# Transformer layer: two half-step feed-forwards, windowed and differential attention, gated merge

A Trainium2 kernel in Tile, and a series of changes to it. Each change is traced through the code, then its result is given.

Each matrix product splits its fp32 operands into a rounded high part and a remainder and sums matmuls of the parts in PSUM, three in `mm3` and two in attention; the large projections also use a seven-product Strassen scheme in `strassen_t` and `project_v`. The first PSUM pool covers the first feed-forward and the projections of q, k, v and gates into dram tiles, the second runs both attention branches as interleaved generator jobs, and the third merges the branches, applies `w_o` and runs the second feed-forward. The large SBUF tiles come from one pool whose tags `big`, `raw`, `w`, `f`, `t` and `gain` each have a fixed number of slots. A tile takes its slot at its first write and gives it back after its last access, and Tile derives the waits between accesses of a tile from its recorded reads and writes.

## The inputs

The reference program's inputs, by name, type and shape:

~~~text
x: float32 [1, 1024, 1024]
ffn1_norm: float32 [1, 1024]
ffn1_w_in: float32 [1, 1024, 5632]
ffn1_w_out: float32 [1, 2816, 1024]
mix_norm: float32 [1, 1024]
w_mix_in: float32 [1, 1024, 5120]
b_gate: float32 [1, 2048]
rel_bias_a: float32 [1, 8, 257]
lambda_q1: float32 [1, 64]
lambda_k1: float32 [1, 64]
lambda_q2: float32 [1, 64]
lambda_k2: float32 [1, 64]
subln_g: float32 [1, 128]
t5_bias: float32 [4, 32]
w_branch_a: float32 [1, 512, 1024]
w_branch_b: float32 [1, 512, 1024]
w_o: float32 [1, 1024, 1024]
ffn2_norm: float32 [1, 1024]
ffn2_w_in: float32 [1, 1024, 5632]
ffn2_w_out: float32 [1, 2816, 1024]
final_norm: float32 [1024]
~~~

## The kernel

This version passes the check below.

~~~python
import math
from contextlib import ExitStack
import concourse.bass as bass
import concourse.tile as tile
from concourse import mybir
from concourse.masks import make_identity
from concourse._compat import with_exitstack
F32 = mybir.dt.float32
F32R = mybir.dt.float32r
AF = mybir.ActivationFunctionType
ALU = mybir.AluOpType
PSUM = bass.MemoryType.PSUM
DRAM = bass.MemoryType.DRAM
P = 128
S = 1024
D = 1024
NT = S // P
KT = D // P
HALF = 512
FF = 2816
NF = FF // P
A_HEADS, A_DIM = 8, 64
B_HEADS, B_DIM = 4, 64
REL_CLIP = 128
EPS = 1e-6
BIG = 1e30
LAMBDA_INIT = 0.8 - 0.6 * math.exp(0.0)
QA, KA, VA, QB, KB, VB, GATE = 0, 512, 1024, 1536, 2048, 2560, 3072
T5_RUNS = [
    (-1023, -91, 15), (-90, -64, 14), (-63, -46, 13), (-45, -32, 12),
    (-31, -23, 11), (-22, -16, 10), (-15, -12, 9), (-11, -8, 8),
    (-7, -7, 7), (-6, -6, 6), (-5, -5, 5), (-4, -4, 4), (-3, -3, 3),
    (-2, -2, 2), (-1, -1, 1), (0, 0, 0), (1, 1, 17), (2, 2, 18), (3, 3, 19),
    (4, 4, 20), (5, 5, 21), (6, 6, 22), (7, 7, 23), (8, 11, 24),
    (12, 15, 25), (16, 22, 26), (23, 31, 27), (32, 45, 28), (46, 128, 29),
]
RAW, WU, TF, TT = 5, 20, 10, 4
WA = 640
EA = 768
WB = 1024
EB = 1152
@with_exitstack
def hybrid_layer_kernel(ctx, tc, x, ffn1_norm, ffn1_w_in, ffn1_w_out, mix_norm, w_mix_in,
                        b_gate, rel_bias_a, lambda_q1, lambda_k1, lambda_q2, lambda_k2,
                        subln_g, t5_bias, w_branch_a, w_branch_b, w_o, ffn2_norm,
                        ffn2_w_in, ffn2_w_out, final_norm, out):
    nc = tc.nc
    x, out = x[0], out[0]
    w_mix = w_mix_in[0]
    const = ctx.enter_context(tc.tile_pool(name="const", bufs=1))
    small = ctx.enter_context(tc.tile_pool(name="small", bufs=4))
    sb = ctx.enter_context(tc.tile_pool(name="sb", bufs=1))
    dram = ctx.enter_context(tc.tile_pool(name="dram", bufs=1, space=DRAM))
    def big(shape, name, dtype=F32R):
        return sb.tile(shape, dtype, tag="big", bufs=14, name=name)
    def raw_tile(shape, name="raw", dtype=F32):
        return sb.tile(shape, dtype, tag="raw", bufs=RAW, name=name)
    def unit(shape, name="unit"):
        return sb.tile(shape, F32R, tag="w", bufs=WU, name=name)
    def temp(shape, name="temp"):
        return sb.tile(shape, F32, tag="f", bufs=TF, name=name)
    def wtemp(shape, name, dtype=F32):
        return sb.tile(shape, dtype, tag="t", bufs=TT, name=name)
    def branch_unit(shape, name):
        return wtemp(shape, name, F32R)
    ident = const.tile([P, P], F32, name="ident")
    make_identity(nc, ident)
    neg_half = const.tile([P, 1], F32, name="neg_half")
    nc.vector.memset(neg_half, -0.5)
    def split(src, hi, lo, scale=None, on_pool=False):
        if scale is None:
            nc.scalar.copy(out=hi, in_=src)
        else:
            nc.scalar.activation(out=hi, in_=src, func=AF.Copy, scale=scale)
        h = hi.bitcast(F32)
        if scale is None:
            (nc.gpsimd if on_pool else nc.vector).tensor_tensor(out=lo, in0=src, in1=h, op=ALU.subtract)
        else:
            nc.vector.scalar_tensor_tensor(out=lo, in0=src, scalar=scale, in1=h,
                                           op0=ALU.mult, op1=ALU.subtract)
    def split_units(src, make=unit):
        hi, lo = (make(list(src.shape), n) for n in ("whi", "wlo"))
        split(src, hi, lo)
        return hi, lo
    def add(out_, a, b, op=ALU.add):
        nc.vector.tensor_tensor(out=out_, in0=a, in1=b, op=op)
    def w_cols(w, c0, n, k0=0, nk=KT):
        return w.rearrange("(k p) f -> p k f", p=P)[:, k0:k0 + nk, c0:c0 + n]
    def load(src, tile_):
        nc.sync.dma_start(out=tile_, in_=src)
        return tile_
    def move(eng, dst, src):
        eng.dma_start(out=dst.bitcast(F32), in_=src.bitcast(F32))
    def mm3(ps, a, b, first, last):
        nc.tensor.matmul(ps, a[0], b[0], start=first, stop=False)
        nc.tensor.matmul(ps, a[0], b[1], start=False, stop=False)
        nc.tensor.matmul(ps, a[1], b[0], start=False, stop=last)
    def load_gain(g):
        t = sb.tile([P, D], F32, tag="gain", bufs=1, name="gain")
        nc.scalar.dma_start(out=t, in_=g.partition_broadcast(P))
        return t
    def rstd_of(ssq, n):
        v = small.tile([P, 1], F32, tag="v", name="v")
        nc.vector.tensor_scalar(out=v, in0=ssq, scalar1=1.0 / n, scalar2=EPS,
                                op0=ALU.mult, op1=ALU.add)
        r = small.tile([P, 1], F32, tag="r", name="r")
        nc.gpsimd.tensor_tensor(out=r, in0=v, in1=neg_half, op=ALU.pow)
        return r
    def rms_row(xt, gain, dst, on_pool):
        ssq = small.tile([P, 2], F32, tag="ssq", name="ssq")
        halves = [slice(d * HALF, (d + 1) * HALF) for d in range(2)]
        for d, c in enumerate(halves):
            nc.scalar.activation(out=dst[d], in_=xt[:, c], func=AF.Square, accum_out=ssq[:, d:d + 1])
        nc.vector.tensor_tensor(out=ssq[:, 0:1], in0=ssq[:, 0:1], in1=ssq[:, 1:2], op=ALU.add)
        r = rstd_of(ssq[:, 0:1], D)
        for d, c in enumerate(halves):
            if on_pool:
                nc.scalar.activation(out=dst[d], in_=xt[:, c], func=AF.Copy, scale=r)
                nc.gpsimd.tensor_tensor(out=dst[d], in0=dst[d], in1=gain[:, c], op=ALU.mult)
            else:
                nc.vector.scalar_tensor_tensor(out=dst[d], in0=xt[:, c], scalar=r, in1=gain[:, c],
                                               op0=ALU.mult, op1=ALU.mult)
    PRODUCTS = (("A11", "B11"), ("A12", "B21"), ("S1", "T1"), ("S2", "T2"),
                ("S3", "T3"), ("S4", "B22"), ("A22", "N4"))
    U_OPS = tuple(a for a, _ in PRODUCTS)
    def new_u():
        return {n: tuple(big([P, 4, HALF], f"{n}{c}") for c in "hl") for n in U_OPS}
    def norm_pair(pr, xt, gain, u, ps, on_pool=True):
        xn = []
        for h in range(2):
            n = [temp([P, HALF], "xn") for _ in range(2)]
            rms_row(xt[h], gain, n, on_pool and pr < 3)
            xn.append(n)
        c = slice(pr * P, (pr + 1) * P)
        def block(h, d):
            tr = ps.tile([P, 4, P], F32, tag="tr", bufs=2, name="tr")
            for k in range(4):
                nc.tensor.transpose(tr[:, k, :], xn[h][d][:, k * P:(k + 1) * P], ident)
            return tr
        def put(name, src, on_pool=False):
            hi, lo = u[name]
            split(src, hi[:, :, c], lo[:, :, c], on_pool=on_pool)
        a21 = temp([P, 4, P], "a21")
        nc.scalar.copy(out=a21, in_=block(1, 0))
        a22 = block(1, 1)
        s1 = temp([P, 4, P], "s1")
        add(s1, a22, a21)
        put("A22", a22)
        a11 = block(0, 0)
        put("A11", a11)
        s2, s3, s4 = (temp([P, 4, P], f"s{n}") for n in (2, 3, 4))
        add(s2, s1, a11, ALU.subtract)
        add(s3, a11, a21, ALU.subtract)
        a12 = block(0, 1)
        put("A12", a12)
        add(s4, a12, s2, ALU.subtract)
        for n, s in (("S1", s1), ("S2", s2), ("S4", s4), ("S3", s3)):
            put(n, s, n in ("S4", "S3"))
    def weight_ops(blocks, shape):
        t = {}
        def diff(name, a, b):
            t[name] = wtemp(shape, name)
            add(t[name], a, b, ALU.subtract)
            return t[name]
        def get(name):
            if name == "T1":
                diff("T1", blocks["B12"], blocks["B11"])
            elif name == "T2":
                diff("T2", blocks["B22"], t["T1"])
            elif name == "T3":
                diff("T3", blocks["B22"], blocks["B12"])
            elif name == "N4":
                diff("N4", blocks["B21"], t["T2"])
            return split_units(t[name] if name in t else blocks[name])
        return get
    class Combine:
        def __init__(self, ps, shape, sink):
            self.ps, self.shape, self.sink, self.held = ps, shape, sink, {}
        def acc(self):
            n = math.prod(self.shape[1:])
            full = self.ps.tile([P, HALF], F32, tag="mm", bufs=6, name="prod")[:, :n]
            return full if len(self.shape) == 2 else full.rearrange("p (a b) -> p a b", a=self.shape[1])
        def after(self, m, p):
            h = self.held
            if m == 0:
                h["u"] = temp(self.shape, "u")
                nc.scalar.copy(out=h["u"], in_=p)
            elif m == 1:
                c11 = temp(self.shape, "c11")
                add(c11, p, h["u"])
                self.sink(0, 0, c11)
            elif m == 2:
                h["p5"] = p
            elif m == 3:
                add(h["u"], p, h["u"])
                h["c12"] = temp(self.shape, "c12")
                add(h["c12"], h["p5"], h["u"])
            elif m == 4:
                add(h["u"], p, h["u"])
                c22 = temp(self.shape, "c22")
                add(c22, h["p5"], h["u"])
                self.sink(1, 1, c22)
            elif m == 5:
                add(h["c12"], p, h["c12"])
                self.sink(0, 1, h["c12"])
            else:
                add(h["u"], p, h["u"])
                self.sink(1, 0, h["u"])
    def strassen_t(w, c1, c2, u, ps, make_sink, pieces=1):
        r1, r2 = (load(w_cols(w, c, P), raw_tile([P, KT, P])) for c in (c1, c2))
        get = weight_ops({"B11": r1[:, :4], "B21": r1[:, 4:], "B12": r2[:, :4], "B22": r2[:, 4:]},
                         [P, 4, P])
        n = HALF // pieces
        ops = {}
        for piece in range(pieces):
            c = slice(piece * n, (piece + 1) * n)
            ch = Combine(ps, [P, n], make_sink(piece * n, n))
            for m, (an, bn) in enumerate(PRODUCTS):
                if piece == 0:
                    ops[bn] = get(bn)
                acc = ch.acc()
                for k in range(4):
                    mm3(acc, [v[:, k, :] for v in ops[bn]], [v[:, k, c] for v in u[an]], k == 0, k == 3)
                ch.after(m, acc)
    def ffn_in(w_in, u, ps, h_d, extra=None):
        for j in range(NF):
            if j == 3 and extra:
                extra(ps)
            def make_sink(c0, n, j=j):
                keep = {}
                def sink(th, blk, ap):
                    if blk == 0:
                        nc.scalar.activation(out=ap, in_=ap, func=AF.Silu)
                    keep[th, blk] = ap
                    if (th, 0) in keep and (th, 1) in keep:
                        h = keep[th, 1]
                        nc.vector.tensor_tensor(out=h, in0=h, in1=keep[th, 0], op=ALU.mult)
                        nc.sync.dma_start(out=h_d[j][:, th * HALF + c0:th * HALF + c0 + n], in_=h)
                return sink
            strassen_t(w_in, j * P, FF + j * P, u, ps, make_sink, 2 if j == 0 else 1)
    def ffn_out(w_out, h_d, x_src, x_part, ps, finish):
        xu = [big([P, 2, D], "x", F32) for _ in range(NT // 2)]
        xs = [xu[t // 2][:, t % 2, :] for t in range(NT)]
        for t in range(NT):
            nc.scalar.dma_start(out=xs[t], in_=x_src[t])
        for g in range(NF // 2):
            last = g == NF // 2 - 1
            hs, ws = [], []
            for j in (2 * g, 2 * g + 1):
                hr = load(h_d[j], raw_tile([P, S]))
                wr = load(w_out[j * P:(j + 1) * P, :], raw_tile([P, D]))
                hs.append([split_units(hr[:, c * HALF:(c + 1) * HALF]) for c in range(2)])
                ws.append([split_units(wr[:, c * HALF:(c + 1) * HALF]) for c in range(2)])
            for t in ([4, 0, 5, 1, 6, 2, 7, 3] if last else range(NT)):
                xt = xs[t]
                if last:
                    xt = load(x_part[t], raw_tile([P, D], "xt"))
                tc_ = slice((t % 4) * P, (t % 4 + 1) * P)
                for dh in range(2):
                    c = slice(dh * HALF, (dh + 1) * HALF)
                    po = ps.tile([P, HALF], F32, tag="mm", bufs=6, name="po")
                    for n in range(2):
                        mm3(po, [v[:, tc_] for v in hs[n][t // 4]], ws[n][dh], n == 0, n == 1)
                    nc.vector.scalar_tensor_tensor(out=xt[:, c], in0=po, scalar=0.5, in1=xt[:, c],
                                                   op0=ALU.mult, op1=ALU.add)
                if last:
                    finish(t, xt)
                elif g == NF // 2 - 2:
                    nc.sync.dma_start(out=x_part[t], in_=xt)
    def drams(n, shape, name, dtype=F32):
        return [dram.tile(shape, dtype, name=f"{name}{i}") for i in range(n)]
    h_d = drams(NF, [P, S], "h")
    x_part = drams(NT, [P, D], "xp")
    x_mid = drams(NT, [P, D], "xm")
    x_mix = drams(NT, [P, D], "xx")
    q_d = drams(8, [2, P, S], "q", F32R)
    k_d = drams(8, [2, P, S], "k", F32R)
    v_d = drams(2, [S, 2 * HALF], "v", F32R)
    g_d = drams(2 * KT, [P, S], "g")
    ta_d = drams(KT, [P, S], "ta")
    diag_a = dram.tile([A_HEADS, P, EA], F32, name="diag_a")
    diag_b = dram.tile([B_HEADS, P, EB], F32, name="diag_b")
    rows = lambda a: [a[t * P:(t + 1) * P, :] for t in range(NT)]
    gsub = const.tile([P, P], F32, name="gsub")
    bg = const.tile([P, 16], F32, name="bg")
    neg_lam = const.tile([P, 1], F32, name="neg_lam")
    lams = []
    def setup(ps):
        def stage(shape, name):
            return sb.tile(shape, F32, tag="gain", bufs=1, name=name)
        ea = stage([A_HEADS, EA], "ea")
        n_clip = EA - (2 * REL_CLIP + 1)
        nc.scalar.dma_start(out=ea[:, n_clip:], in_=rel_bias_a[0])
        nc.vector.tensor_scalar(out=ea[:, n_clip:], in0=ea[:, n_clip:], scalar1=-1.0, scalar2=None, op0=ALU.mult)
        nc.vector.tensor_copy(out=ea[:, :n_clip], in_=ea[:, n_clip:n_clip + 1].to_broadcast([A_HEADS, n_clip]))
        nc.scalar.dma_start(out=diag_a, in_=ea.unsqueeze(1).to_broadcast([A_HEADS, P, EA]))
        tb = small.tile([B_HEADS, 32], F32, tag="tb", bufs=1, name="tb")
        nc.scalar.dma_start(out=tb, in_=t5_bias)
        for e0, e1 in ((0, EB - HALF), (EB - HALF, EB)):
            eb = stage([B_HEADS, EB - HALF], "eb")
            for lo, hi, b in T5_RUNS:
                i0, i1 = max(lo + 1023, e0), min(hi + 1024, e1)
                if i0 < i1:
                    nc.vector.tensor_scalar(out=eb[:, i0 - e0:i1 - e0],
                                            in0=tb[:, b:b + 1].to_broadcast([B_HEADS, i1 - i0]),
                                            scalar1=-1.0, scalar2=None, op0=ALU.mult)
            nc.scalar.dma_start(out=diag_b[:, :, e0:e1],
                                in_=eb[:, :e1 - e0].unsqueeze(1).to_broadcast([B_HEADS, P, e1 - e0]))
        for q, k in ((lambda_q1, lambda_k1), (lambda_q2, lambda_k2)):
            qk = []
            for v in (q, k):
                vt = small.tile([P, B_DIM], F32, tag="lv", bufs=2, name="lv")
                nc.scalar.dma_start(out=vt, in_=v[0].partition_broadcast(P))
                qk.append(vt)
            dot = small.tile([P, 1], F32, tag="dot", name="dot")
            nc.vector.tensor_tensor_reduce(out=qk[0], in0=qk[0], in1=qk[1], scale=1.0, scalar=0.0,
                                           op0=ALU.mult, op1=ALU.add, accum_out=dot)
            lams.append(dot)
        nc.scalar.dma_start(out=gsub, in_=subln_g[0].partition_broadcast(P))
        nc.vector.tensor_scalar(out=gsub, in0=gsub, scalar1=1.0 - LAMBDA_INIT, scalar2=None, op0=ALU.mult)
        bg_rows = stage([16, P], "bg_rows")
        nc.scalar.dma_start(out=bg_rows, in_=b_gate[0].rearrange("(j p) -> j p", p=P))
        trb = ps.tile([P, 4, P], F32, tag="tr", bufs=2, name="trb")
        nc.tensor.transpose(trb[:, 0, :16], bg_rows, ident[:16, :16])
        nc.vector.tensor_copy(out=bg, in_=trb[:, 0, :16])
    gain = load_gain(ffn1_norm[0])
    with tc.tile_pool(name="ps1", bufs=1, space=PSUM) as ps:
        u = new_u()
        for pr in range(4):
            xt = [raw_tile([P, D], "xt") for _ in range(2)]
            for h in (1, 0):
                (nc.sync if h else nc.scalar).dma_start(out=xt[h], in_=rows(x)[pr + 4 * h])
            norm_pair(pr, xt, gain, u, ps, False)
        ffn_in(ffn1_w_in[0], u, ps, h_d, setup)
        gain = load_gain(mix_norm[0])
        u2 = {}
        pair = {}
        def finish1(t, xt):
            if not u2:
                u2.update(new_u())
            nc.sync.dma_start(out=x_mid[t], in_=xt)
            pair[t // 4] = xt
            if t < 4:
                norm_pair(t, [pair[0], pair[1]], gain, u2, ps)
        ffn_out(ffn1_w_out[0], h_d, rows(x), x_part, ps, finish1)
        def project_v(br, c0):
            rw = [load(w_cols(w_mix, c0, HALF, 2 * r, 2), raw_tile([P, 2, HALF])) for r in range(4)]
            gets = [weight_ops({"B11": rw[q][:, :, :256], "B12": rw[q][:, :, 256:],
                                "B21": rw[2 + q][:, :, :256], "B22": rw[2 + q][:, :, 256:]},
                               [P, 2, 256]) for q in range(2)]
            def make_sink(a):
                def sink(th, blk, ap):
                    for s in range(2):
                        o = sb.tile([P, HALF], F32R, tag="f", bufs=TF, name="vo")
                        if br == 0:
                            hi = bass.AP(o.tensor, o.offset, [o.ap[0], [256, 2], [192, 2], [1, 64]])
                            lo = bass.AP(o.tensor, o[:, 64:65].offset, [o.ap[0], [256, 2], [64, 2], [1, 64]])
                            src = ap[:, s, :].rearrange("p (a b d) -> p a b d", a=2, b=2)
                        else:
                            hi, lo = (o.rearrange("p (h c d) -> p h c d", h=2, c=2)[:, :, c, :] for c in range(2))
                            src = ap[:, s, :].rearrange("p (h d) -> p h d", h=2)
                        split(src, hi, lo)
                        t = 4 * th + 2 * a + s
                        move(nc.sync, v_d[br][t * P:(t + 1) * P, blk * HALF:(blk + 1) * HALF], o)
                return sink
            ch = [Combine(ps, [P, 2, 256], make_sink(a)) for a in range(2)]
            for ms in ((0, 1, 2), (3, 4), (5, 6)):
                ops = {}
                for a in range(2):
                    for m in ms:
                        an, bn = PRODUCTS[m]
                        if a == 0:
                            ops[m] = [g(bn) for g in gets]
                        acc = ch[a].acc()
                        for s in range(2):
                            c = slice((2 * a + s) * P, (2 * a + s + 1) * P)
                            for k in range(4):
                                mm3(acc[:, s, :], [v[:, k, c] for v in u2[an]],
                                    [v[:, k % 2, :] for v in ops[m][k // 2]], k == 0, k == 3)
                        ch[a].after(m, acc)
        def qk_sink(n):
            def make_sink(c0, w):
                def sink(th, blk, ap):
                    hi = sb.tile([P, w], F32R, tag="f", bufs=TF, name="qkh")
                    lo = ap.bitcast(F32R)
                    split(ap, hi, ap, scale=-0.125 if blk == 0 else None)
                    for c, v in enumerate((hi, lo)):
                        move(nc.sync, (k_d if blk else q_d)[n][c, :, th * HALF + c0:th * HALF + c0 + w], v)
                return sink
            return make_sink
        def gate_sink(j):
            def make_sink(c0, w):
                def sink(th, blk, ap):
                    nc.scalar.activation(out=ap, in_=ap, func=AF.Sigmoid, bias=bg[:, KT * blk + j:KT * blk + j + 1])
                    nc.sync.dma_start(out=g_d[KT * blk + j][:, th * HALF + c0:th * HALF + c0 + w], in_=ap)
                return sink
            return make_sink
        project_v(0, VA)
        project_v(1, VB)
        for n in range(8):
            q0, k0 = (QA, KA) if n < 4 else (QB, KB)
            strassen_t(w_mix, q0 + (n % 4) * P, k0 + (n % 4) * P, u2, ps, qk_sink(n))
        for j in range(KT):
            strassen_t(w_mix, GATE + j * P, GATE + D + j * P, u2, ps, gate_sink(j))
    ys = []
    with tc.tile_pool(name="ps2", bufs=1, space=PSUM) as ps:
        e1, e2 = (small.tile([P, 1], F32, tag="le", bufs=2, name="le") for _ in range(2))
        nc.scalar.activation(out=e1, in_=lams[0], func=AF.Exp)
        nc.scalar.activation(out=e2, in_=lams[1], func=AF.Exp)
        nc.vector.tensor_tensor(out=e2, in0=e2, in1=e1, op=ALU.subtract)
        nc.vector.tensor_scalar(out=neg_lam, in0=e2, scalar1=-LAMBDA_INIT, scalar2=None, op0=ALU.add)
        def load_qkv(n):
            qs, ks = big([P, 2, S], "qs"), big([P, 2, S], "ks")
            for h in range(2):
                for c in range(2):
                    half = slice(64 * (h ^ c), 64 * (h ^ c) + 64)
                    move(nc.sync, qs[half, h, :], q_d[n][c, 64 * h:64 * h + 64, :])
            for c in range(2):
                move(nc.sync, ks[64 * c:64 * c + 64], k_d[n][0].rearrange("(h p) s -> p h s", p=64))
            kl = big([P, 2, S], "kl")
            move(nc.sync, kl[:, 0, :], k_d[n][1])
            vt = big([P, NT, 256], "vt")
            move(nc.sync, vt, v_d[n // 4].rearrange("(t p) c -> p t c", p=P)[:, :, (n % 4) * 256:(n % 4 + 1) * 256])
            return qs, ks, kl, vt
        def scores(qkv, h, i, k0, w):
            qs, ks, kl, _ = qkv
            n = 1 if w <= HALF else 2
            wc = w // n
            sc = ps.tile([P, 2, HALF], F32, tag="sc", bufs=2, name="sc")
            r, c = slice(64 * h, 64 * h + 64), slice(i * P, (i + 1) * P)
            for m in range(n):
                kc = slice(k0 + m * wc, k0 + (m + 1) * wc)
                nc.tensor.matmul(sc[:, m, :wc], qs[:, h, c], ks[:, h, kc], start=True, stop=False)
                nc.tensor.matmul(sc[:, m, :wc], qs[r, h, c], kl[r, 0, kc], start=False, stop=True)
            return sc[:, :n, :wc], n
        def softmax(sc, n, nb, dst, rs):
            mn = small.tile([P, 1], F32, tag="mn", name="mn")
            d3 = dst.rearrange("p (n w) -> p n w", n=n)
            nc.vector.tensor_tensor_reduce(out=d3, in0=sc, in1=nb.rearrange("p (n w) -> p n w", n=n),
                                           scale=1.0, scalar=3e38, op0=ALU.add, op1=ALU.min, accum_out=mn)
            nc.scalar.activation(out=dst, in_=dst, func=AF.Exp, bias=mn, scale=-1.0, accum_out=rs)
        def transpose_p(blocks):
            pt = ps.tile([P, 4, P], F32, tag="pt", bufs=2, name="pt")
            for b, p in enumerate(blocks):
                nc.tensor.transpose(pt[:, b, :], p, ident)
            return split_units(pt[:, :len(blocks), :].rearrange("p b q -> p (b q)"))
        def bias_rows(dst, diag, h, length, w):
            src = bass.AP(diag.tensor, diag.offset + h * P * length + P - 1, [[length - 1, P], [1, w]])
            nc.sync.dma_start(out=dst, in_=src)
            nc.gpsimd.memset(dst[0:64, w - 64:w], BIG)
            if diag is diag_a:
                nc.gpsimd.memset(dst[64:128, 0:64], BIG)
        def run(jobs, filler=None):
            live = []
            for step, job in enumerate(list(jobs) + [None] * 4):
                for g in [job] + live[::-1] if job else live[::-1]:
                    next(g, None)
                live = (live + [job] if job else live)[-4:]
        def jobs_a(pr):
            ctx_ = {}
            def job(sb_, h):
                if not ctx_:
                    ctx_["qkv"] = load_qkv(pr)
                    ctx_["y"] = big([P, 2, S], "y")
                    ys.append(ctx_["y"])
                    ctx_["nb"] = big([P, 2, S], "nb", F32)
                    for hh in range(2):
                        bias_rows(ctx_["nb"][:, hh, :WA], diag_a, 2 * pr + hh, EA, WA)
                qkv, y, nb = (ctx_[n] for n in ("qkv", "y", "nb"))
                vt = qkv[3]
                i0, i1 = 2 * sb_, 2 * sb_ + 1
                first = [max(0, i - 4) for i in (i0, i1)]
                slots = [(kb, s) for kb in range(first[1], i0 + 1) for s in range(2)]
                if first[0] < first[1]:
                    slots.append((first[0], 0))
                slots.append((i1, 1))
                pms = []
                for s, i in enumerate((i0, i1)):
                    w = (i - first[s] + 1) * P
                    sc, n = scores(qkv, h, i, first[s] * P, w)
                    pm = raw_tile([P, D], "pm")[:, :w]
                    rs = small.tile([P, 1], F32, tag="rs", name="rs")
                    softmax(sc, n, nb[:, h, WA - w:WA], pm, rs)
                    ri = small.tile([P, 1], F32, tag="ri", name="ri")
                    nc.vector.reciprocal(out=ri, in_=rs)
                    nc.gpsimd.tensor_tensor(out=pm, in0=pm, in1=ri.to_broadcast([P, w]), op=ALU.mult)
                    pms.append(pm)
                yield
                yield
                pts = []
                for u0 in range(0, len(slots), 4):
                    pts.append(transpose_p([pms[s][:, (kb - first[s]) * P:(kb - first[s] + 1) * P]
                                            for kb, s in slots[u0:u0 + 4]]))
                yield
                pv = ps.tile([P, 256], F32, tag="pv", bufs=2, name="pv")
                b = 0
                while b < len(slots):
                    kb, s = slots[b]
                    nq = 2 if b + 1 < len(slots) and slots[b + 1][0] == kb else 1
                    o = (b % 4) * P
                    for c in range(2):
                        nc.tensor.matmul(pv[:, s * P:(s + nq) * P], vt[:, kb, 128 * h:128 * h + 128],
                                         pts[b // 4][c][:, o:o + nq * P], start=(b == 0 and c == 0),
                                         stop=(b + nq == len(slots) and c == 1))
                    b += nq
                if h == 0:
                    ctx_["ysum"] = temp([P, 256], "ysum")
                ysum = ctx_["ysum"]
                rh, rl = slice(64 * h, 64 * h + 64), slice(64 - 64 * h, 128 - 64 * h)
                nc.scalar.copy(out=ysum[rh, :], in_=pv[rl, :])
                nc.vector.tensor_tensor(out=ysum[rh, :], in0=pv[rh, :], in1=ysum[rh, :], op=ALU.add)
                if h == 1:
                    c = slice(sb_ * 256, (sb_ + 1) * 256)
                    split(ysum, y[:, 0, c], y[:, 1, c], on_pool=True)
            return [job(sb_, h) for sb_ in range(4) for h in range(2)]
        def branch_a():
            for jj in range(KT // 2):
                wr = load(w_cols(w_branch_a[0], jj * 256, 256, 0, 4), sb.tile([P, 4, 256], F32, tag="gain", bufs=1, name="wa"))
                for j in (2 * jj, 2 * jj + 1):
                    w = split_units(wr[:, :, (j % 2) * P:(j % 2 + 1) * P], branch_unit)
                    for n in range(2):
                        c = slice(n * HALF, (n + 1) * HALF)
                        gl = load(g_d[j][:, c], temp([P, HALF], "gl"))
                        pb = ps.tile([P, HALF], F32, tag="pv", bufs=2, name="pb")
                        for k in range(4):
                            mm3(pb, [v[:, k, :] for v in w], [ys[k][:, v, c] for v in range(2)], k == 0, k == 3)
                        nc.vector.tensor_tensor(out=gl, in0=pb, in1=gl, op=ALU.mult)
                        nc.sync.dma_start(out=ta_d[j][:, c], in_=gl)
                        yield
        def jobs_b(hb, filler):
            ctx_ = {}
            def job(i):
                if not ctx_:
                    ctx_["qkv"] = load_qkv(4 + hb)
                    ctx_["y"] = big([P, 2, S], "y")
                    ys.append(ctx_["y"])
                    ctx_["nb"] = ctx_["qkv"][2][:, 1, :].bitcast(F32)
                    bias_rows(ctx_["nb"], diag_b, hb, EB, WB)
                qkv, y, nb = (ctx_[n] for n in ("qkv", "y", "nb"))
                vt = qkv[3]
                w = (i + 1) * P
                pr, rs = [], []
                for r in range(2):
                    sc, n = scores(qkv, r, i, 0, w)
                    pm = raw_tile([P, WB], "pm")[:, :w]
                    s_ = small.tile([P, 1], F32, tag="rs", name="rs")
                    softmax(sc, n, nb[:, WB - w:], pm, s_)
                    pr.append(pm)
                    rs.append(s_)
                r1, r2 = (small.tile([P, 1], F32, tag="ri", name="ri") for _ in range(2))
                nc.vector.reciprocal(out=r1, in_=rs[0])
                nc.vector.reciprocal(out=r2, in_=rs[1])
                nc.vector.scalar_tensor_tensor(out=r2, in0=r2, scalar=neg_lam, in1=rs[0],
                                               op0=ALU.mult, op1=ALU.mult)
                nc.scalar.activation(out=pr[1], in_=pr[1], func=AF.Copy, scale=r2)
                nc.gpsimd.tensor_tensor(out=pr[0], in0=pr[0], in1=pr[1], op=ALU.add)
                yield
                yield
                pts = []
                for b0 in range(0, i + 1, 4):
                    pts.append(transpose_p([pr[0][:, b * P:(b + 1) * P] for b in range(b0, min(b0 + 4, i + 1))]))
                if i % 2:
                    next(filler, None)
                yield
                pv = ps.tile([P, 256], F32, tag="pv", bufs=2, name="pv")
                for kb in range(i + 1):
                    c = slice((kb % 4) * P, (kb % 4 + 1) * P)
                    pt = pts[kb // 4]
                    nc.tensor.matmul(pv, pt[0][:, c], vt[:, kb, :], start=kb == 0, stop=False)
                    nc.tensor.matmul(pv[:, 0:P], pt[1][:, c], vt[:, kb, 0:P], start=False, stop=kb == i)
                o1 = temp([P, P], "o1")
                nc.scalar.activation(out=o1, in_=pv[:, P:], func=AF.Copy, scale=r1)
                nc.vector.scalar_tensor_tensor(out=o1, in0=pv[:, 0:P], scalar=r1, in1=o1,
                                               op0=ALU.mult, op1=ALU.add)
                sq = temp([P, P], "sq")
                ssq = small.tile([P, 1], F32, tag="ssqb", name="ssq")
                nc.vector.tensor_tensor_reduce(out=sq, in0=o1, in1=o1, scale=1.0, scalar=0.0,
                                               op0=ALU.mult, op1=ALU.add, accum_out=ssq)
                rr = rstd_of(ssq, P)
                nc.vector.scalar_tensor_tensor(out=o1, in0=o1, scalar=rr, in1=gsub,
                                               op0=ALU.mult, op1=ALU.mult)
                yield
                tr = ps.tile([P, 4, P], F32, tag="pt", bufs=2, name="try")
                nc.tensor.transpose(tr[:, 0, :], o1, ident)
                c = slice(i * P, (i + 1) * P)
                split(tr[:, 0, :], y[:, 0, c], y[:, 1, c])
            return [job(i) for i in range(NT)]
        jobs = []
        for pr in range(4):
            jobs += jobs_a(pr)
        filler = branch_a()
        for hb in range(4):
            jobs += jobs_b(hb, filler)
        run(jobs)
        for _ in filler:
            pass
    with tc.tile_pool(name="ps3", bufs=1, space=PSUM) as ps:
        def cols(v, g):
            return v.rearrange("p (h c) -> p h c", h=2)[:, :, g * 256:(g + 1) * 256]
        m0 = [big([P, 4, HALF], f"m0{c}") for c in "hlhl"]
        m1 = [big([P, 4, HALF], f"m0{c}") for c in "hlhl"]
        ms = [[], []]
        for jj in range(KT // 2):
            wr = load(w_cols(w_branch_b[0], jj * 256, 256, 0, 4), raw_tile([P, 4, 256]))
            for j in (2 * jj, 2 * jj + 1):
                w = split_units(wr[:, :, (j % 2) * P:(j % 2 + 1) * P], branch_unit)
                for g in range(2):
                    gl = load(cols(g_d[KT + j], g), temp([P, 2, 256], "gl"))
                    ta = load(cols(ta_d[j], g), temp([P, 2, 256], "tA"))
                    pb = ps.tile([P, HALF], F32, tag="mm", bufs=6, name="pb").rearrange("p (h c) -> p h c", h=2)
                    for k in range(4):
                        mm3(pb, [v[:, k, :] for v in w], [cols(ys[4 + k][:, v, :], g) for v in range(2)],
                            k == 0, k == 3)
                    nc.vector.tensor_tensor(out=gl, in0=pb, in1=gl, op=ALU.mult)
                    nc.vector.tensor_tensor(out=gl, in0=gl, in1=ta, op=ALU.add)
                    m = ([m0[2 * (j // 4) + c][:, j % 4, :] for c in range(2)] if g == 0 else
                         [m1[2 * (j // 4) + c][:, j % 4, :] for c in range(2)])
                    split(gl.rearrange("p h c -> p (h c)"), *m)
                    ms[g].append(m)
        gain = load_gain(ffn2_norm[0])
        u3 = None
        for g in range(2):
            toks = [2 * g + 4, 2 * g, 2 * g + 5, 2 * g + 1]
            xt = {t: load(x_mid[t], raw_tile([P, D], "xt")) for t in toks}
            for dh in range(2):
                c = slice(dh * HALF, (dh + 1) * HALF)
                for group in ([toks] if (g, dh) != (1, 1) else [toks[:2], toks[2:]]):
                    po = {t: ps.tile([P, HALF], F32, tag="mm", bufs=6, name="po") for t in group}
                    for k in range(KT):
                        w = split_units(load(w_o[0][k * P:(k + 1) * P, c], wtemp([P, HALF], "wr")))
                        for t in group:
                            n = 2 * (t // 4) + t % 2
                            mm3(po[t], [v[:, n * P:(n + 1) * P] for v in ms[g][k]], w, k == 0, k == KT - 1)
                    for t in group:
                        nc.vector.tensor_tensor(out=xt[t][:, c], in0=po[t], in1=xt[t][:, c], op=ALU.add)
                        if dh == 1:
                            nc.sync.dma_start(out=x_mix[t], in_=xt[t])
                            if t < 4:
                                if u3 is None:
                                    u3 = new_u()
                                norm_pair(t, [xt[t], xt[t + 4]], gain, u3, ps)
        ffn_in(ffn2_w_in[0], u3, ps, h_d)
        gain_f = load_gain(final_norm)
        def finish2(t, xt):
            o = raw_tile([P, D], "o")
            rms_row(xt, gain_f, [o[:, :HALF], o[:, HALF:]], False)
            nc.sync.dma_start(out=out[t * P:(t + 1) * P, :], in_=o)
        ffn_out(ffn2_w_out[0], h_d, x_mix, x_part, ps, finish2)
_INS = ['x', 'ffn1_norm', 'ffn1_w_in', 'ffn1_w_out', 'mix_norm', 'w_mix_in', 'b_gate', 'rel_bias_a',
        'lambda_q1', 'lambda_k1', 'lambda_q2', 'lambda_k2', 'subln_g', 't5_bias', 'w_branch_a',
        'w_branch_b', 'w_o', 'ffn2_norm', 'ffn2_w_in', 'ffn2_w_out', 'final_norm']
_OUTS = [((1, S, D), 'float32')]
def kernel(**inputs):
    import numpy as _np
    import concourse.bacc as _bacc
    import concourse.tile as _tile
    from concourse import mybir as _mybir
    from concourse.bass_utils import run_bass_kernel_spmd as _run
    nc = _bacc.Bacc("TRN2", target_bir_lowering=False, num_devices=1)
    arrays, args = {}, []
    for name in _INS:
        a = _np.ascontiguousarray(inputs[name])
        arrays[f"in_{name}_dram"] = a
        args.append(nc.dram_tensor(f"in_{name}_dram", a.shape, _mybir.dt.from_np(a.dtype), kind="ExternalInput").ap())
    for i, (shape, dtype) in enumerate(_OUTS):
        dt = _mybir.dt.from_np(_np.dtype(dtype))
        args.append(nc.dram_tensor(f"out_{i}_dram", shape, dt, kind="ExternalOutput").ap())
    with _tile.TileContext(nc) as tc:
        hybrid_layer_kernel(tc, *args)
    r = _run(nc, [arrays], core_ids=[0])
    got = tuple(r.results[0][f"out_{i}_dram"] for i in range(len(_OUTS)))
    return got[0]
~~~

## The check

Each version is built for the chip and then run in the instruction-level simulator with its race detector on. The run must end, and the outputs must be finite and agree with the reference within bounds. A version can fail by a data race (a PSUM bank conflict among them), a semaphore race, a deadlock, NaN or inf, wrong values, a read of memory that it has not written, or a refusal by the build. The simulator fills memory that was never written with NaN and refuses most reads of bytes that still belong to an earlier tile. Tile gives a tile its slot at its first write; tiles of one tag take their slots in the order in which the code first writes them, while other ready work may be reordered; a deadlock over slots is found when the kernel is built.

## Change 1, to the kernel above

~~~diff
--- before.py
+++ after.py
@@ -285,6 +285,9 @@
     bg = const.tile([P, 16], F32, name="bg")
     neg_lam = const.tile([P, 1], F32, name="neg_lam")
     lams = []
+    def skewed(diag, h, length, p0, p1, c0, c1):
+        return bass.AP(diag.tensor, diag.offset + h * P * length + P - 1 + p0 * (length - 1) + c0,
+                       [[length - 1, p1 - p0], [1, c1 - c0]])
     def setup(ps):
         def stage(shape, name):
             return sb.tile(shape, F32, tag="gain", bufs=1, name=name)
@@ -306,6 +309,13 @@
                                             scalar1=-1.0, scalar2=None, op0=ALU.mult)
             nc.scalar.dma_start(out=diag_b[:, :, e0:e1],
                                 in_=eb[:, :e1 - e0].unsqueeze(1).to_broadcast([B_HEADS, P, e1 - e0]))
+        far = small.tile([64, 64], F32, tag="far", bufs=1, name="far")
+        nc.vector.memset(far, BIG)
+        for diag, heads, length, w in ((diag_a, A_HEADS, EA, WA), (diag_b, B_HEADS, EB, WB)):
+            for h in range(heads):
+                nc.gpsimd.dma_start(out=skewed(diag, h, length, 0, 64, w - 64, w), in_=far)
+                if diag is diag_a:
+                    nc.gpsimd.dma_start(out=skewed(diag, h, length, 64, P, 0, 64), in_=far)
         for q, k in ((lambda_q1, lambda_k1), (lambda_q2, lambda_k2)):
             qk = []
             for v in (q, k):
@@ -395,11 +405,11 @@
                     nc.sync.dma_start(out=g_d[KT * blk + j][:, th * HALF + c0:th * HALF + c0 + w], in_=ap)
                 return sink
             return make_sink
-        project_v(0, VA)
-        project_v(1, VB)
         for n in range(8):
             q0, k0 = (QA, KA) if n < 4 else (QB, KB)
-            strassen_t(w_mix, q0 + (n % 4) * P, k0 + (n % 4) * P, u2, ps, qk_sink(n))
+            strassen_t(w_mix, q0 + (n % 4) * P, k0 + (n % 4) * P, u2, ps, qk_sink(n), 1 if n else 2)
+            if n < 2:
+                project_v(n, (VA, VB)[n])
         for j in range(KT):
             strassen_t(w_mix, GATE + j * P, GATE + D + j * P, u2, ps, gate_sink(j))
     ys = []
@@ -445,11 +455,7 @@
                 nc.tensor.transpose(pt[:, b, :], p, ident)
             return split_units(pt[:, :len(blocks), :].rearrange("p b q -> p (b q)"))
         def bias_rows(dst, diag, h, length, w):
-            src = bass.AP(diag.tensor, diag.offset + h * P * length + P - 1, [[length - 1, P], [1, w]])
-            nc.sync.dma_start(out=dst, in_=src)
-            nc.gpsimd.memset(dst[0:64, w - 64:w], BIG)
-            if diag is diag_a:
-                nc.gpsimd.memset(dst[64:128, 0:64], BIG)
+            nc.sync.dma_start(out=dst, in_=skewed(diag, h, length, 0, P, 0, w))
         def run(jobs, filler=None):
             live = []
             for step, job in enumerate(list(jobs) + [None] * 4):
@@ -665,7 +671,7 @@
     for i, (shape, dtype) in enumerate(_OUTS):
         dt = _mybir.dt.from_np(_np.dtype(dtype))
         args.append(nc.dram_tensor(f"out_{i}_dram", shape, dt, kind="ExternalOutput").ap())
-    with _tile.TileContext(nc) as tc:
+    with _tile.TileContext(nc, schedule_with_timeline_sim=True) as tc:
         hybrid_layer_kernel(tc, *args)
     r = _run(nc, [arrays], core_ids=[0])
     got = tuple(r.results[0][f"out_{i}_dram"] for i in range(len(_OUTS)))
~~~

The change writes the BIG mask values into diag_a and diag_b during setup, drops the memsets in bias_rows, interleaves project_v with the q/k projections, splits the first one in two, and turns on schedule_with_timeline_sim. Two things are to be checked: whether the far writes through skewed hit exactly the masked elements, ordered before bias_rows reads, and whether the split strassen_t leaves enough WU slots.

`skewed` starts at `h * P * length + P - 1 + p0 * (length - 1) + c0` and steps `length - 1` per row, so cell (p, c) is element 127 - p + c of row p. That index is at most 766 of `EA` = 768 and 1150 of `EB` = 1152, so every cell has its own element. The two `far` calls therefore name exactly the cells that `bias_rows` used to overwrite: rows 0 to 63 of the last 64 columns, and for `diag_a` rows 64 to 127 of columns 0 to 63. Broadcast, `far` write and read come from three queues but access one dram tile in that code order, so Tile makes each wait for the completion of the one before.

With `pieces` 2, `ops` keeps seven pairs, 14 of 20 `w` slots, and piece 1 calls no `get`. Before it, the last `ffn_out` group holds 16 units, and its matmuls need none written later, so they finish and release them. `project_v` then asks for 12, 8 and 8 units. No holder waits for a later unit.

Verdict: it passes the check.

Result: the version passed the check.

## Change 2, on top of change 1

~~~diff
--- before.py
+++ after.py
@@ -34,7 +34,8 @@
     (4, 4, 20), (5, 5, 21), (6, 6, 22), (7, 7, 23), (8, 11, 24),
     (12, 15, 25), (16, 22, 26), (23, 31, 27), (32, 45, 28), (46, 128, 29),
 ]
-RAW, WU, TF, TT = 5, 20, 10, 4
+RAW, WU, TF, TT = 6, 20, 8, 3
+FP = 2
 WA = 640
 EA = 768
 WB = 1024
@@ -65,6 +66,7 @@
         return wtemp(shape, name, F32R)
     ident = const.tile([P, P], F32, name="ident")
     make_identity(nc, ident)
+    junk = const.tile([P, HALF], mybir.dt.bfloat16, name="junk")
     neg_half = const.tile([P, 1], F32, name="neg_half")
     nc.vector.memset(neg_half, -0.5)
     def split(src, hi, lo, scale=None, on_pool=False):
@@ -110,15 +112,15 @@
         ssq = small.tile([P, 2], F32, tag="ssq", name="ssq")
         halves = [slice(d * HALF, (d + 1) * HALF) for d in range(2)]
         for d, c in enumerate(halves):
-            nc.scalar.activation(out=dst[d], in_=xt[:, c], func=AF.Square, accum_out=ssq[:, d:d + 1])
+            nc.scalar.activation(out=junk, in_=xt[:, c], func=AF.Square, accum_out=ssq[:, d:d + 1])
         nc.vector.tensor_tensor(out=ssq[:, 0:1], in0=ssq[:, 0:1], in1=ssq[:, 1:2], op=ALU.add)
         r = rstd_of(ssq[:, 0:1], D)
-        for d, c in enumerate(halves):
+        for c in halves:
             if on_pool:
-                nc.scalar.activation(out=dst[d], in_=xt[:, c], func=AF.Copy, scale=r)
-                nc.gpsimd.tensor_tensor(out=dst[d], in0=dst[d], in1=gain[:, c], op=ALU.mult)
+                nc.scalar.activation(out=dst[:, c], in_=xt[:, c], func=AF.Copy, scale=r)
+                nc.gpsimd.tensor_tensor(out=dst[:, c], in0=dst[:, c], in1=gain[:, c], op=ALU.mult)
             else:
-                nc.vector.scalar_tensor_tensor(out=dst[d], in0=xt[:, c], scalar=r, in1=gain[:, c],
+                nc.vector.scalar_tensor_tensor(out=dst[:, c], in0=xt[:, c], scalar=r, in1=gain[:, c],
                                                op0=ALU.mult, op1=ALU.mult)
     PRODUCTS = (("A11", "B11"), ("A12", "B21"), ("S1", "T1"), ("S2", "T2"),
                 ("S3", "T3"), ("S4", "B22"), ("A22", "N4"))
@@ -126,16 +128,13 @@
     def new_u():
         return {n: tuple(big([P, 4, HALF], f"{n}{c}") for c in "hl") for n in U_OPS}
     def norm_pair(pr, xt, gain, u, ps, on_pool=True):
-        xn = []
         for h in range(2):
-            n = [temp([P, HALF], "xn") for _ in range(2)]
-            rms_row(xt[h], gain, n, on_pool and pr < 3)
-            xn.append(n)
+            rms_row(xt[h], gain, xt[h], on_pool and pr < 3)
         c = slice(pr * P, (pr + 1) * P)
         def block(h, d):
             tr = ps.tile([P, 4, P], F32, tag="tr", bufs=2, name="tr")
             for k in range(4):
-                nc.tensor.transpose(tr[:, k, :], xn[h][d][:, k * P:(k + 1) * P], ident)
+                nc.tensor.transpose(tr[:, k, :], xt[h][:, d * HALF + k * P:d * HALF + (k + 1) * P], ident)
             return tr
         def put(name, src, on_pool=False):
             hi, lo = u[name]
@@ -237,7 +236,7 @@
                         nc.vector.tensor_tensor(out=h, in0=h, in1=keep[th, 0], op=ALU.mult)
                         nc.sync.dma_start(out=h_d[j][:, th * HALF + c0:th * HALF + c0 + n], in_=h)
                 return sink
-            strassen_t(w_in, j * P, FF + j * P, u, ps, make_sink, 2 if j == 0 else 1)
+            strassen_t(w_in, j * P, FF + j * P, u, ps, make_sink, FP if j == 0 else 1)
     def ffn_out(w_out, h_d, x_src, x_part, ps, finish):
         xu = [big([P, 2, D], "x", F32) for _ in range(NT // 2)]
         xs = [xu[t // 2][:, t % 2, :] for t in range(NT)]
@@ -407,7 +406,7 @@
             return make_sink
         for n in range(8):
             q0, k0 = (QA, KA) if n < 4 else (QB, KB)
-            strassen_t(w_mix, q0 + (n % 4) * P, k0 + (n % 4) * P, u2, ps, qk_sink(n), 1 if n else 2)
+            strassen_t(w_mix, q0 + (n % 4) * P, k0 + (n % 4) * P, u2, ps, qk_sink(n), 1 if n else FP)
             if n < 2:
                 project_v(n, (VA, VB)[n])
         for j in range(KT):
@@ -649,7 +648,7 @@
         gain_f = load_gain(final_norm)
         def finish2(t, xt):
             o = raw_tile([P, D], "o")
-            rms_row(xt, gain_f, [o[:, :HALF], o[:, HALF:]], False)
+            rms_row(xt, gain_f, o, False)
             nc.sync.dma_start(out=out[t * P:(t + 1) * P, :], in_=o)
         ffn_out(ffn2_w_out[0], h_d, x_mix, x_part, ps, finish2)
 _INS = ['x', 'ffn1_norm', 'ffn1_w_in', 'ffn1_w_out', 'mix_norm', 'w_mix_in', 'b_gate', 'rel_bias_a',
~~~

The change normalizes xt in place in norm_pair, sends the Square output to a shared junk tile, and sets RAW, TF and TT to 6, 8 and 3. Two things are to be checked: whether the x_mid and x_mix stores read xt before rms_row overwrites it, and whether the eight TF slots suffice while S4 and S3 of u3 wait for m1's slots.

In `finish1`, `nc.sync.dma_start(out=x_mid[t], in_=xt)` stands before `norm_pair`, and row t + 4 was stored by an earlier call. In the `w_o` loop `toks` also lists t + 4 before t, and `nc.sync.dma_start(out=x_mix[t], in_=xt[t])` precedes `norm_pair`. Each store is a recorded reader of `xt`, so the in-place write waits for its completion. In `rms_row`, `r` depends on both Square sums, so neither half is overwritten before both are read. `junk` is never read.

The first ten `u3` tiles and `m1`'s four fill the 14 `big` slots, so S4 and S3 wait and `s3` and `s4` of each early pair stay in `f`. Pair 1 uses 2 + 5 = 7 of 8 slots. Pair 2 starts with 4 held, adds `a21`, `s1`, `s2`, `s3`, and `s4` takes the slot `a21` leaves after `s3`. The matmuls of tokens 7 and 3, the last readers of `m1`, use no `f` slot, so they run, S4 and S3 get their slots, and the sums drain. In `t`, the two T1 and the first T2 of `project_v` take the three slots, and each T2 frees its T1 for the next difference.

Verdict: it passes the check.

Result: the version passed the check.

## Change 3, to the kernel above

~~~diff
--- before.py
+++ after.py
@@ -34,7 +34,11 @@
     (4, 4, 20), (5, 5, 21), (6, 6, 22), (7, 7, 23), (8, 11, 24),
     (12, 15, 25), (16, 22, 26), (23, 31, 27), (32, 45, 28), (46, 128, 29),
 ]
-RAW, WU, TF, TT = 5, 20, 10, 4
+RAW, WU, TF, TT = 6, 20, 8, 3
+FP = 2
+LG = 2
+RATE = (.5, .5, .5, .5)
+FPL = ('T3', 'N4', 'B22')
 WA = 640
 EA = 768
 WB = 1024
@@ -65,6 +69,7 @@
         return wtemp(shape, name, F32R)
     ident = const.tile([P, P], F32, name="ident")
     make_identity(nc, ident)
+    junk = const.tile([P, HALF], mybir.dt.bfloat16, name="junk")
     neg_half = const.tile([P, 1], F32, name="neg_half")
     nc.vector.memset(neg_half, -0.5)
     def split(src, hi, lo, scale=None, on_pool=False):
@@ -78,9 +83,9 @@
         else:
             nc.vector.scalar_tensor_tensor(out=lo, in0=src, scalar=scale, in1=h,
                                            op0=ALU.mult, op1=ALU.subtract)
-    def split_units(src, make=unit):
+    def split_units(src, make=unit, on_pool=False):
         hi, lo = (make(list(src.shape), n) for n in ("whi", "wlo"))
-        split(src, hi, lo)
+        split(src, hi, lo, on_pool=on_pool)
         return hi, lo
     def add(out_, a, b, op=ALU.add):
         nc.vector.tensor_tensor(out=out_, in0=a, in1=b, op=op)
@@ -323,14 +328,15 @@
         trb = ps.tile([P, 4, P], F32, tag="tr", bufs=2, name="trb")
         nc.tensor.transpose(trb[:, 0, :16], bg_rows, ident[:16, :16])
         nc.vector.tensor_copy(out=bg, in_=trb[:, 0, :16])
-    gain = load_gain(ffn1_norm[0])
     with tc.tile_pool(name="ps1", bufs=1, space=PSUM) as ps:
         u = new_u()
         for pr in range(4):
             xt = [raw_tile([P, D], "xt") for _ in range(2)]
-            for h in (1, 0):
-                (nc.sync if h else nc.scalar).dma_start(out=xt[h], in_=rows(x)[pr + 4 * h])
-            norm_pair(pr, xt, gain, u, ps, False)
+            for h in range(2):
+                load(rows(x)[pr + 4 * h], xt[h])
+            if pr == 0:
+                gain = load_gain(ffn1_norm[0])
+            norm_pair(pr, xt, gain, u, ps)
         ffn_in(ffn1_w_in[0], u, ps, h_d, setup)
         gain = load_gain(mix_norm[0])
         u2 = {}
@@ -395,11 +401,11 @@
                     nc.sync.dma_start(out=g_d[KT * blk + j][:, th * HALF + c0:th * HALF + c0 + w], in_=ap)
                 return sink
             return make_sink
-        project_v(0, VA)
-        project_v(1, VB)
         for n in range(8):
             q0, k0 = (QA, KA) if n < 4 else (QB, KB)
-            strassen_t(w_mix, q0 + (n % 4) * P, k0 + (n % 4) * P, u2, ps, qk_sink(n))
+            strassen_t(w_mix, q0 + (n % 4) * P, k0 + (n % 4) * P, u2, ps, qk_sink(n), 1 if n else FP)
+            if n < 2:
+                project_v(n, (VA, VB)[n])
         for j in range(KT):
             strassen_t(w_mix, GATE + j * P, GATE + D + j * P, u2, ps, gate_sink(j))
     ys = []
~~~

The change resizes RAW, TF and TT, declares a junk tile and unused constants, loads the first gain after the first xt pair, enables the pool path there, and interleaves project_v with the q/k projections. Two things are to be checked: whether eight TF slots cover xn and s1 to s4 in norm_pair, and whether three TT slots cover the differences of both gets in project_v.

One `norm_pair` writes four `xn` tiles, `a21` and `s1` to `s4` into `f`. In the `u3` calls `m1` still holds four `big` slots, so S4 and S3 wait and each of pairs 0 and 1 keeps `s3` and `s4`. Pair 2 thus starts with 4 held and its four `xn` make 8. The blocks are transposed in the order (1, 0), (1, 1), (0, 0), (0, 1), and the freed `xn` slots go to `a21`, `s1`, `s2` and `s3`; `s4` takes the slot that `a21` or `s1` leaves. Tokens 7 and 3, whose matmuls end `m1`, need no `f` slot.

In `project_v` the two T1 tiles take two `t` slots and the first T2 the third. Each T2 is the last difference to read its T1, so the second T2 and then T3 reuse those slots. T3, T3 and N4 pass through one slot while both T2 live, and the last N4 takes the first T2's.

`gain` is loaded before its first `norm_pair`, and the pool multiply reads only SBUF tiles, as the Trainium skill's PSUM page requires of GpSimd.

Verdict: it passes the check.

Result: the version passed the check.

## Change 4, on top of change 1

~~~diff
--- before.py
+++ after.py
@@ -405,11 +405,11 @@
                     nc.sync.dma_start(out=g_d[KT * blk + j][:, th * HALF + c0:th * HALF + c0 + w], in_=ap)
                 return sink
             return make_sink
+        project_v(0, VA)
+        project_v(1, VB)
         for n in range(8):
             q0, k0 = (QA, KA) if n < 4 else (QB, KB)
-            strassen_t(w_mix, q0 + (n % 4) * P, k0 + (n % 4) * P, u2, ps, qk_sink(n), 1 if n else 2)
-            if n < 2:
-                project_v(n, (VA, VB)[n])
+            strassen_t(w_mix, q0 + (n % 4) * P, k0 + (n % 4) * P, u2, ps, qk_sink(n))
         for j in range(KT):
             strassen_t(w_mix, GATE + j * P, GATE + D + j * P, u2, ps, gate_sink(j))
     ys = []
~~~

The change moves both project_v calls back ahead of the q/k loop and runs every q/k strassen_t in one piece, keeping the skewed masks and schedule_with_timeline_sim. Two things are to be checked: whether project_v can take its raw, w, f and t slots straight after finish1, and whether single-piece qk_sink writes cover all of q_d and k_d before load_qkv reads them.

After `finish1`, the `raw` slots still held belong to `xt` tiles; once `rms_row` has scaled them into `xn` and `x_mid` is stored they leave, so four `rw` tiles fit in 5 slots. The last `ffn_out` group holds 16 of 20 `w` units; the first four units of `project_v` take the rest, and the other eight of its first twelve follow as token 7's and token 3's matmuls end, which write no unit. In `f`, a pair needs at most 4 + 1 + 4 = 9 of 10. Its S4 and S3 tiles wait only for the four `xu` slots, freed by the `x_part` stores one group earlier. In `t`, two T1 and two T2 make 4, and T3 reuses T1's slots.

With `pieces` 1, `make_sink` gets c0 = 0 and w = 512. The four sink calls carry (0, 0), (1, 1), (0, 1) and (1, 0) as (th, blk), so each of `q_d[n]` and `k_d[n]` receives columns 0 to 511 and 512 to 1023 for c = 0 and 1. All eight n are written before `load_qkv` stands in the code, and its loads wait as readers of those dram tiles.

Verdict: it passes the check.

Result: the version passed the check.

## Change 5, on top of change 1

~~~diff
--- before.py
+++ after.py
@@ -34,7 +34,8 @@
     (4, 4, 20), (5, 5, 21), (6, 6, 22), (7, 7, 23), (8, 11, 24),
     (12, 15, 25), (16, 22, 26), (23, 31, 27), (32, 45, 28), (46, 128, 29),
 ]
-RAW, WU, TF, TT = 5, 20, 10, 4
+RAW, WU, TF, TT = 6, 20, 8, 3
+FP = 2
 WA = 640
 EA = 768
 WB = 1024
@@ -143,12 +144,12 @@
         a21 = temp([P, 4, P], "a21")
         nc.scalar.copy(out=a21, in_=block(1, 0))
         a22 = block(1, 1)
-        s1 = temp([P, 4, P], "s1")
+        s1 = wtemp([P, 4, P], "s1")
         add(s1, a22, a21)
         put("A22", a22)
         a11 = block(0, 0)
         put("A11", a11)
-        s2, s3, s4 = (temp([P, 4, P], f"s{n}") for n in (2, 3, 4))
+        s2, s3, s4 = (wtemp([P, 4, P], f"s{n}") for n in (2, 3, 4))
         add(s2, s1, a11, ALU.subtract)
         add(s3, a11, a21, ALU.subtract)
         a12 = block(0, 1)
@@ -237,7 +238,7 @@
                         nc.vector.tensor_tensor(out=h, in0=h, in1=keep[th, 0], op=ALU.mult)
                         nc.sync.dma_start(out=h_d[j][:, th * HALF + c0:th * HALF + c0 + n], in_=h)
                 return sink
-            strassen_t(w_in, j * P, FF + j * P, u, ps, make_sink, 2 if j == 0 else 1)
+            strassen_t(w_in, j * P, FF + j * P, u, ps, make_sink, FP if j == 0 else 1)
     def ffn_out(w_out, h_d, x_src, x_part, ps, finish):
         xu = [big([P, 2, D], "x", F32) for _ in range(NT // 2)]
         xs = [xu[t // 2][:, t % 2, :] for t in range(NT)]
@@ -407,7 +408,7 @@
             return make_sink
         for n in range(8):
             q0, k0 = (QA, KA) if n < 4 else (QB, KB)
-            strassen_t(w_mix, q0 + (n % 4) * P, k0 + (n % 4) * P, u2, ps, qk_sink(n), 1 if n else 2)
+            strassen_t(w_mix, q0 + (n % 4) * P, k0 + (n % 4) * P, u2, ps, qk_sink(n), 1 if n else FP)
             if n < 2:
                 project_v(n, (VA, VB)[n])
         for j in range(KT):
~~~

The change moves s1 to s4 of norm_pair from tag f to tag t, sets RAW, TF and TT to 6, 8 and 3, and names the piece count FP. Two things are to be checked: whether the three t slots can serve s1 to s4 and the later wr loads while u3 waits for m1's slots, and whether eight TF slots cover xn and a21.

In the `w_o` loop `m0` is free once g = 0's matmuls end, but `m1` is read until g = 1's last matmul. `u3` writes A22, A11, A12, S1 and S2, ten `big` tiles; with `m1`'s four that is 14, so S4 waits for `m1`, and S3 behind it. In pair 0, `s1`, `s2`, `s3` take the three `t` slots and `s4` reuses `s1`'s. The S2 split frees `s2`'s slot, but `s3` and `s4` stay, unread by their splits.

`norm_pair` for pair 1 follows with no `wr` between. Its `s1` takes the third slot. `add(s2, s1, a11, ALU.subtract)` then needs a fourth, and `s1` cannot leave before that add reads it. The `wr` tiles of g = 1 come after this `s2` in tag `t`. So `s2` waits for `s3` and `s4` of pair 0, they wait for S4 and S3, those wait for `m1`, `m1` waits for g = 1's matmuls, and these wait for `wr` behind `s2`.

Tag `f` is no obstacle: four `xn` and `a21` are 5 of 8. The circle on `t` leaves nothing that can advance.

Verdict: it deadlocks.

Result: the version deadlocked.

~~~text
DeadlockException: Deadlock detected!
Tile gain_18786 (needed by I-18787, InstDMACopy from kernel.py::101) is waiting for a slot of tag 'gain' (without tag= or offset=, a tile's tag is its name) of pool 'sb' (bufs=1); all of that tag's slots are held by gain_14419.
Tile raw_15657 (needed by I-15658, InstDMACopy from kernel.py::91) is waiting for a slot of tag 'raw' (without tag= or offset=, a tile's tag is its name) of pool 'sb' (bufs=6); all of that tag's slots are held by raw_15399, raw_15401, xt_14895, xt_14897, xt_14899, xt_14901.
[cut]
~~~

## Change 6, on top of change 2

~~~diff
--- before.py
+++ after.py
@@ -142,7 +142,7 @@
         a21 = temp([P, 4, P], "a21")
         nc.scalar.copy(out=a21, in_=block(1, 0))
         a22 = block(1, 1)
-        s1 = temp([P, 4, P], "s1")
+        s1 = wtemp([P, 4, P], "s1")
         add(s1, a22, a21)
         put("A22", a22)
         a11 = block(0, 0)
~~~

The change allocates s1 in norm_pair with wtemp, on tag t, instead of temp, on tag f; s2, s3 and s4 stay on f. Two things are to be checked: whether s1 can be released by its S1 split without needing a wr tile that follows it in tag t, and whether three TT slots still serve weight_ops in the strassen_t calls after norm_pair.

`s1` has two readers: `add(s2, s1, a11, ALU.subtract)` and the split of `put`'s S1. In the `u3` calls A22, A11, A12, S1 and S2 are ten `big` tiles, and with `m1`'s four they fill 14; the slots S1 and S2 need come from `m0`, whose last matmuls use `wr` tiles written before `s1`. Only S4 and S3 wait for `m1`, and they read `s4` and `s3` in `f`. `f` then holds 2 tiles entering pair 1 and 4 entering pair 2, and `a21`, `s2`, `s3`, `s4` bring the latter to 8 of 8. So each `s2` is written, each `s1` leaves `t`, and the `wr` loads behind it proceed, including those for tokens 7 and 3 that end `m1`.

In `strassen_t`, T1 takes one `t` slot and T2 a second and reads T1. T3 takes the third while T1, already split, leaves. N4 takes that slot and reads T2. At most three are live, and pair 3's `s1`, which precedes T1 in the tag, is released as above.

Verdict: it passes the check.

Result: the version passed the check.
